# A change to a kernel

A Trainium2 kernel in raw Bass. Each change is traced through the code before it is run; then its result is given, and at the end why.

## The inputs

From the reference program:

~~~python
D_MODEL = 1024
BATCH = 1
SEQ = 1024
DEPTH = 1
DEC_BATCH = 8
DEC_SEQ = 8
PAST_LEN = 4096
PAGE_SIZE = 128
A_HEADS = 6
A_HEAD_DIM = 64
A_WIDTH = A_HEADS * A_HEAD_DIM
DECAY_LORA = 64
ICLR_LORA = 64
GATE_LORA = 128
A_COLS = 3 * A_WIDTH + DECAY_LORA + ICLR_LORA + GATE_LORA
B_HEADS = 6
B_NOPE_DIM = 64
B_ROPE_DIM = 32
B_V_DIM = 64
B_WIDTH = B_HEADS * B_V_DIM
KV_RANK = 256
ROPE_BASE = 10000.0
B_COLS = B_HEADS * (B_NOPE_DIM + B_ROPE_DIM) + KV_RANK + B_ROPE_DIM
Q_BLOCK = 128
C_GROUPS = 4
C_GROUP_DIM = 64
C_WIDTH = C_GROUPS * C_GROUP_DIM
POOL_WINDOWS = (2, 4, 8, 16)
POOL_PREFIX = 15
IN_COLS = A_COLS + B_COLS + C_WIDTH
D_FF = 2816
CONV_WIDTH = 3
NORM_EPS = 1e-6
GN_EPS = A_HEAD_DIM * 1e-5
kernel_name = 'hymba_rwkv7_mla_pool_convglu_step'
~~~

The reference program's inputs, by name, type and shape:

~~~text
x_prompt: float32 [1, 1024, 1024]
x_sample: float32 [8, 8, 1024]
cache_kv_latent: float32 [1, 320, 128, 256]
cache_k_rope: float32 [1, 320, 128, 32]
page_table: int32 [8, 32]
state_wkv: float32 [1, 8, 6, 64, 64]
state_shift: float32 [1, 8, 1408]
state_pool: float32 [1, 8, 15, 256]
state_conv: float32 [1, 8, 2, 2816]
norm_mix_g: float32 [1, 1024]
w_in: float32 [1, 1024, 2528]
mu_shift: float32 [1, 1408]
decay_w0: float32 [1, 384]
decay_w2: float32 [1, 64, 384]
iclr_a0: float32 [1, 384]
iclr_a2: float32 [1, 64, 384]
gate_g2: float32 [1, 128, 384]
k_k: float32 [1, 384]
k_a: float32 [1, 384]
r_k: float32 [1, 6, 64]
lnx_w: float32 [1, 384]
lnx_b: float32 [1, 384]
kv_norm_g: float32 [1, 256]
w_uk: float32 [1, 256, 6, 64]
w_uv: float32 [1, 256, 6, 64]
pool_w: float32 [1, 4, 64, 64]
pool_scale: float32 [1, 256]
w_out: float32 [1, 1024, 1024]
norm_ffn_g: float32 [1, 1024]
w_up: float32 [1, 1024, 5632]
conv_w: float32 [1, 3, 2816]
conv_b: float32 [1, 2816]
w_down: float32 [1, 2816, 1024]
norm_final_g: float32 [1024]
~~~

## The kernel

This version passes the check below. Parts that the changes do not touch are left out, as marked.

~~~python
from contextlib import ExitStack
import numpy as np
import concourse.bass as bass
from concourse import mybir
ALU = mybir.AluOpType
ACT = mybir.ActivationFunctionType
AX_X = mybir.AxisListType.X
AX_XY = mybir.AxisListType.XY
F32 = mybir.dt.float32
F32R = mybir.dt.float32r
I32 = mybir.dt.int32
P = 128
# ... lines 13 to 51 left out
for _name, _n in (("ident", P), ("ones", P), ("head_ones", P), ("rot", P), ("keep_p", P), ("keep_s", P),
# ... lines 53 to 56 left out
NCONST = sum(n for _, n in CONST.values())
def constants():
# ... lines 59 to 64 left out
    put("ident", s == t)
# ... lines 66 to 89 left out
    put("rope_of", 16.0 * (i[:, None] // 16 % 2 == np.arange(2)[None]))
    put("head_sel", (i[:, None] // HD == np.arange(2)[None]))
    pos = np.concatenate([np.arange(SEQ), NPAGE * PAGE + np.tile(np.arange(TS), NB)]).astype(f)
    inv = (f(10000.0) ** (-np.arange(0, ROPE, 2, dtype=f) / f(ROPE))).astype(f)
    ang = (pos[:, None] * inv[None]).astype(f)
    rope = np.stack([np.tile(np.cos(ang).T, (8, 1)), np.tile(np.sin(ang).T, (8, 1))], 1).astype(f)
    fresh = np.ones((P, TPAD), f)
    fresh[:, 0:SEQ:CHUNK] = 0.0
    fresh[:, SEQ::TS] = 0.0
    key = np.arange(NS)
    row = np.arange(P)
    seq = np.arange(NB // 2)[None, :] + NB // 2 * (row[:, None] // HD)
    new = (key // TS == seq[:, :, None]) & (key % TS <= row[:, None, None] % TS)
    newmask = np.where(new, 0.0, NEG).astype(f).reshape(P, NB // 2 * NS)
    heads = np.zeros((P, 3, 32 + P), f)
    for m in range(3):
        for half in range(2):
            heads[HD * half:HD * half + HD, m, 2 * m + half] = 1.0
            heads[2 * m + half:96:32, m, 32 + HD * half:32 + HD * half + HD] = 1.0
    return {"c_heads": heads, "c_const": c, "c_rope": rope, "c_fresh": fresh, "c_newmask": newmask}
def build(nc, I, outs, upto="all"):
    (y_prompt, y_sample, kv_p, kr_p, wkv_p, shift_p, pool_p, conv_p, kv_s, kr_s, wkv_s, shift_s, pool_s,
     conv_s) = outs
    ctx = ExitStack()
    with ctx:
        def sb(name, words, dt=F32, parts=P):
            return ctx.enter_context(nc.sbuf_tensor(name, [parts, words], dt))
        stage_sems = []
        def sem(name):
            stage_sems.append(nc.alloc_semaphore(name))
            return stage_sems[-1]
        YR = 6
        s_po, s_wo, s_co = (nc.alloc_semaphore(n) for n in ("pool_shift_out", "states_out", "history_out"))
        s_nat = nc.alloc_semaphore("rows_out")
        s_y = [nc.alloc_semaphore(f"final_out{i}") for i in range(YR)]
        s_xo = [nc.alloc_semaphore(f"x_spilled{i}") for i in range(3)]
        w_in_sem, s_w, s_wu = ([nc.alloc_semaphore(f"{n}{i}") for i in range(k)]
                               for n, k in (("w_in_in", 2), ("w_out_in", 2), ("w_ffn_in", 3)))
        def new_stage():
            nc.clear_and_free_semaphores(list(stage_sems))
            stage_sems.clear()
            nc.all_engine_barrier()
        banks8 = ctx.enter_context(nc.psum_tensor("bank", [P, 8 * 512], F32))
        PS = [banks8[:, 512 * i:512 * (i + 1)] for i in range(8)]
        R0 = 0
        RA = R0 + KD * T
        RS = RA + KD * T
        RC = RS + A_TILES * TPAD
        RW = RC + (NCONST + 7) // 8 * 8
        RM = RW + 4 * KD * P
        RK_ = RM + 1632
        WORK = 15296
        arena = sb("arena", RK_ + WORK)
        base = 16512
        def lay(name, word, words, dt=F32):
            assert word % 8 == 0 and word + words <= RK_ + WORK, (name, word, words)
            return nc.alloc_sbuf_tensor_at(name, [P, words], dt, offset=base + 4 * word)
        res = lay("residualT", R0, KD * T)
        actA = lay("mixedT", RA, KD * T)
        sT_ = lay("rwkv_streamsT", RS, A_TILES * TPAD)
        con = lay("constants", RC, NCONST)
        wring = lay("weight_ring", RW, 4 * KD * P)
        small = lay("small", RM, 1632)
        work = lay("work", RK_, WORK)
        xT = res[:, :].rearrange("p (k t) -> p k t", k=KD)
        mixT = actA[:, :].rearrange("p (k t) -> p k t", k=KD)
        sT = sT_[:, :].rearrange("p (m t) -> p m t", m=A_TILES)
        spill = nc.dram_tensor("residual_spill", (P, KD, T), F32, kind="Internal").ap()
        def tiled(ap, k=KD):
            return ap.rearrange("p (k t) -> p k t", k=k)
        def split_pair(name, word_hi, word_lo, words, k):
            hi, lo = lay(name + "_hi", word_hi, words, F32R), lay(name + "_lo", word_lo, words, F32R)
            return tiled(hi[:, :], k), tiled(lo[:, :], k)
        def product(pe, out, w, x, first, last):
            pe.matmul(out, w[0], x[0], start=first, stop=False)
            pe.matmul(out, w[1], x[0], start=False, stop=False)
            return pe.matmul(out, w[0], x[1], start=False, stop=last)
# ... lines 167 to 172 stand in the diff
            assert at[0] <= 1632, at
            return small[:, at[0] - n:at[0]]
        vecs = piece(NVEC + 2)[:, 0:NVEC]
        shiftT = piece(A_TILES * NB).rearrange("p (m b) -> p m b", m=A_TILES)
        lnx = piece(6)
        pool_words = piece(2 * 120)
        poolT = pool_words.rearrange("p (m q) -> p m q", m=2)
        key_heads = pool_words[:, 0:96].rearrange("p (m c) -> p m c", m=3)
        rope_at = pool_words[:, 96:128].bitcast(I32).rearrange("p (x g) -> p x g", x=NB // 2)
        convT = piece(FT * 16).rearrange("p (m q) -> p m q", m=FT)
        stat = piece(32)
        epsc = piece(4)
        ckv_new = piece(RANK + ROPE)[0:NS, :]
        new_t = piece(RANK + ROPE)[0:NS, :]
        halves = piece(12)
        shift_out = piece(9 * A_TILES).rearrange("p (j m) -> p j m", m=A_TILES)
        def vec(name, k):
            return vecs[:, VEC[name][0] + k:VEC[name][0] + k + 1]
        def chain(eng, signal):
            count = [0]
            def link(ins):
                count[0] += 1
                ins.then_inc(signal, 1)
                eng.wait_ge(signal, count[0])
            return link
        class Carve:
            def __init__(self, base=0):
                self.at = base
            def take(self, n):
                self.at += n
                assert self.at <= WORK, self.at
                return work[:, self.at - n:self.at]
        xn = split_pair("normedT", R0, RA, KD * T, KD)
        XR = A_TILES * TPAD - 3 * D
        xraw = [sT_[:, XR + i * D:XR + (i + 1) * D].rearrange("p (k t) -> p k t", k=KD) for i in range(3)]
        w_in_raw = [tiled(work[:, WORK - (2 - i) * KD * P:][:, 0:KD * P]) for i in range(2)]
        c_hi = sem("norm_hi")
        STATES_AT = 4
        cw = Carve()
        XS = 4
        xin = [cw.take(D) for _ in range(XS)]
        xsc = [cw.take(D) for _ in range(2)]
        sq_junk = cw.take(D)
        g_rows = cw.take(D)
        vrows = cw.take(P)
        shrows = cw.take(A_COLS)
        cvrows = cw.take(DFF)
        plrows = cw.take(CW)
        s_const, s_vec, s_st, s_g = sem("consts_in"), sem("vectors_in"), sem("states_in"), sem("gain_in")
        s_x = [sem(f"x_in{i}") for i in range(XS)]
        x_sq, x_rt, x_rs, x_sc = sem("x_squared"), sem("x_root"), sem("x_recip"), sem("x_scaled")
        t_raw, t_nrm, c_nrm = sem("raw_turned"), sem("norm_turned"), sem("norm_copied")
        c_raw = [sem(f"raw_copied{j}") for j in range(2)]
        t_vec, c_vec, t_st, c_st = sem("vec_turned"), sem("vec_copied"), sem("state_turned"), sem("state_copied")
        s_eps = sem("eps_set")
        def rows_of(i):
            return P if i < TT - 1 else NS
        with nc.Block() as block:
            def copy_raw(eng_copy, eng, i, j):
                n = rows_of(i)
                eng.wait_ge(t_raw, i + 1)
                if i >= 3:
                    eng.wait_ge(s_xo[i % 3], 16 * (i // 3))
                eng_copy(xraw[i % 3][:, 4 * j:4 * j + 4, 0:n],
                         tiled(PS[4 * (i % 2) + j][:, :], 4)[:, :, 0:n]).then_inc(c_raw[j], 1)
            def spill_x(sp, i):
                n = rows_of(i)
                for j in range(2):
                    sp.wait_ge(c_raw[j], i + 1)
                sp.dma_start(spill[:, :, i * P:i * P + n], xraw[i % 3][:, :, 0:n]).then_inc(s_xo[i % 3], 16)
            def norm_hi(act, i):
                n = rows_of(i)
                act.wait_ge(t_nrm, i + 1)
                for j in range(2):
                    nc.scalar.copy(xn[0][:, 4 * j:4 * j + 4, i * P:i * P + n],
                                   tiled(PS[4 * (i % 2) + 2 + j][:, :], 4)[:, :, 0:n]).then_inc(c_hi, 1)
# ... lines 249 to 256 left out
            def _(sp):
                for i in range(TT):
# ... lines 259 to 265 left out
                    if i == 0:
                        sp.dma_start(con[:, :], I["c_const"]).then_inc(s_const, 16)
# ... lines 268 to 338 left out
            def _(pe):
                def turn_states():
                    pe.wait_ge(c_nrm, 2 * STATES_AT)
                    pe.wait_ge(s_vec, 16 * len(VEC))
                    pe.transpose(PS[6][:, 0:NVEC], vrows[0:NVEC, :], ident[0:NVEC, 0:NVEC]).then_inc(t_vec, 1)
                    pe.wait_ge(s_st, 80)
                    pe.wait_ge(c_vec, 1)
                    for m in range(A_TILES):
                        pe.transpose(PS[6][:, 128 + NB * m:128 + NB * m + NB], shrows[0:NB, m * P:(m + 1) * P],
                                     ident[0:NB, 0:NB])
                    for m, n in enumerate((126, 120)):
                        pe.transpose(PS[6][:, 216 + 126 * m:216 + 126 * m + n], plrows[0:n, m * P:(m + 1) * P],
                                     ident[0:n, 0:n])
                    for m in range(FT):
                        last = pe.transpose(PS[7][:, 16 * m:16 * m + 16], cvrows[0:16, m * P:(m + 1) * P],
                                            ident[0:16, 0:16])
                    last.then_inc(t_st, 1)
                pe.wait_ge(s_const, 16)
                for i in range(TT):
                    n = rows_of(i)
                    for which, (src, b0) in enumerate(((xin[i % XS], 0), (xsc[i % 2], 2))):
# ... lines 360 to 370 left out
                        for k in range(KD):
                            bank = PS[4 * (i % 2) + b0 + k // 4]
                            last = pe.transpose(bank[:, (k % 4) * P:(k % 4) * P + n], src[0:n, k * P:(k + 1) * P],
                                                ident[0:n, 0:n])
# ... lines 375 to 422 left out
        with nc.Block() as block:
# ... lines 424 to 452 left out
            def _(act):
                in_hi(act, 0)
                for i, (cols, (kind, j)) in enumerate(tiles):
# ... lines 456 to 470 left out
                    for c, (t0, n) in enumerate(CH):
                        g = 3 * i + c
                        act.wait_ge(proj_mm, g + 1)
                        bank = PS[g % 8]
                        k = min(n, SEQ - t0)
                        ins = nc.scalar.copy(p_seq[0:m, t0:t0 + k], bank[0:m, 0:k])
                        if c == 2:
                            src = bank[0:m, k:k + NS]
# ... lines 479 to 581 left out
        with nc.Block() as block:
# ... lines 583 to 668 left out
            def _(pe):
# ... lines 670 to 674 left out
                for q, src in enumerate((po_p, po_s[:, 0:120], po_s[:, 120:240], shift_out)):
# ... lines 676 to 678 left out
                    pe.transpose(PS[6][0:n, q * P:q * P + P], src, ident).then_inc(po_t, 1)
# ... lines 680 to 719 left out
                for i in range(TT):
# ... lines 721 to 724 left out
                    for k in range(2):
                        pe.transpose(PS[6 + i % 2][0:n, k * P:(k + 1) * P], ckv[:, k, i * P:i * P + n], ident)
                    pe.transpose(PS[6 + i % 2][0:n, 256:288], rp[64:96, 1, i * P:i * P + n],
                                 ident[64:96, 64:96]).then_inc(n_t, 1)
# ... lines 729 to 826 left out
        with nc.Block() as block:
# ... lines 828 to 847 left out
            def _(pool):
# ... lines 849 to 863 left out
                for q in range(NQ):
                    for f in range(2):
# ... lines 866 to 869 left out
                        nc.gpsimd.tensor_scalar(diag[f], ident, stat_a[:, 3, it:it + 1], None, ALU.mult
# ... lines 871 to 878 left out
            def _(pe):
# ... lines 880 to 885 left out
                def keys(m):
                    take(("keys", m))
                    for half, b in enumerate(banks_of["keys", m]):
                        for k in range(2):
                            for f in range(2):
                                h = 2 * m + f
                                last = pe.matmul(PS[b][HD * f:HD * f + HD, :], w_uk[:, k, h * HD:(h + 1) * HD],
                                                 ckv[:, k, 512 * half:512 * half + 512], start=(k == 0),
                                                 stop=(k == 1), skip_group_check=True)
# ... lines 895 to 910 left out
                def turn(u):
                    q, b0 = units[u]
                    for f in range(2):
# ... lines 914 to 917 left out
                        for b in range(min(4, pairs[q][1] + 1 - b0)):
                            last = pe.transpose(PS[4 + f][:, b * P:(b + 1) * P],
                                                prob[it % 3][:, (b0 + b) * P:(b0 + b + 1) * P], ident)
                        last.then_inc(p_t[f], 1)
                def values(u):
# ... lines 923 to 929 left out
                    for b in range(b0, min(b0 + 4, i + 1)):
                        for f in range(2):
                            h = 2 * m + f
                            last = pe.matmul(out[HD * f:HD * f + HD, 0:P], vnat[:, b, h * HD:(h + 1) * HD],
                                             probT[2 * (u % 2) + f][:, (b - b0) * P:(b - b0 + 1) * P],
                                             start=(b == 0), stop=(b == i), skip_group_check=True)
                    if u == units_of[q][-1]:
                        pe.wait_ge(p_diag, 2 * q + 2)
                        for f in range(2):
                            last = pe.matmul(out[HD * f:HD * f + HD, P:2 * P], ones[:, 0:HD], diag[f], start=True,
                                             stop=True, skip_group_check=True)
# ... lines 941 to 957 left out
            def _(dve):
                def softmax_max(it):
                    (m, i), f = pairs[it // 2], it % 2
                    w = (i + 1) * P
                    bank = [PS[b] for b in banks_of["item", it]]
                    dve.wait_ge(sc_mm, it + 1)
                    own = bank[-1][:, (i % 4) * P:(i % 4) * P + P]
                    dve.tensor_tensor(own, own, C("causal"), ALU.add).then_inc(sc_masked, 1)
                    n_max = sum(1 + pairs[j // 2][1] // 4 for j in range(it))
                    if w > 512:
                        dve.tensor_reduce(stat_a[:, 0, it:it + 1], bank[0][:, :], AX_X, ALU.max).then_inc(sc_max, 1)
                    dve.wait_ge(sc_masked, it + 1)
                    a = 1 if w > 512 else 0
                    dve.tensor_reduce(stat_a[:, a, it:it + 1], bank[a][:, 0:w - 512 * a], AX_X,
# ... lines 972 to 1063 left out
        with nc.Block() as block:
# ... lines 1065 to 1093 left out
            def _(pe):
                for m in range(3):
                    for k in range(2):
                        pe.transpose(PS[7 - m][:, k * P:(k + 1) * P],
                                     w_uk[:, k, m * P:(m + 1) * P], ident).then_inc(wu_t, 1)
# ... lines 1099 to 1181 left out
        with nc.Block() as block:
# ... lines 1183 to 1215 left out
            def _(pe):
                def rope_scores(x, both):
                    for q in range(4):
                        rows = slice(32 * q, 32 * q + 32)
                        for f in range(2):
                            keys = both[rows, :, ROPE_T:].rearrange("p n (t f c) -> p f n t c", t=8, f=2)[:, f]
                            out = PS[q][HD * f:HD * f + HD, 0:2 * P]
                            last = pe.matmul(out.rearrange("p (n r c u) -> p n u r c", n=2, r=4, u=2),
                                             q_blk[rows, KB - 1, x, f, :], keys, start=False, stop=True,
                                             skip_group_check=True)
                    return last
                def new_token_scores():
                    for x in range(NX):
                        for b in range(KB):
                            for q in range(2):
                                rows = slice(32 * q, 32 * q + 32)
                                for f in range(2):
                                    last = pe.matmul(PS[4 + q][HD * f:HD * f + HD, 32 * x:32 * x + 32],
                                                     q_blk[rows, b, x, f, :], new_t[rows, 32 * b:32 * b + 32],
                                                     start=(b == 0), stop=(b == KB - 1), skip_group_check=True)
                    last.then_inc(h_mm, 1)
                def turn_new_weights():
                    pe.wait_ge(h_exp, NX)
                    pe.wait_ge(p_rn0, 1)
                    for x in range(NX):
                        last = pe.transpose(PS[6][0:NS, x * P:(x + 1) * P], pr[:, x * NS:(x + 1) * NS], ident)
                    last.then_inc(h_t, 1)
                def new_token_values():
                    pe.wait_ge(h_cp, 1)
                    for x in range(NX):
                        pe.matmul(PS[7 - x // 2][:, x % 2 * RANK:(x % 2 + 1) * RANK], prT[0:NS, x * P:(x + 1) * P],
                                  ckv_new[:, 0:RANK], start=True, stop=True).then_inc(h_o, 1)
                def dscores(s):
                    x, g = steps[s]
                    if s >= 1:
                        pe.wait_ge(dp_exp, s)
                    a, b_ = (j % NK for j in loads_of(s))
                    pe.wait_ge(k_t, max(loads_of(s)) + 1)
                    both = key_t[:, a:b_ + 1:b_ - a]
                    for b in range(KB - 1):
                        for q in range(4):
                            rows = slice(32 * q, 32 * q + 32)
                            for f in range(2):
                                out = PS[q][HD * f:HD * f + HD, 0:2 * P]
                                keys = both[rows, :, f * 4 * RANK:(f + 1) * 4 * RANK]
                                keys = keys.rearrange("p j (r c) -> p j r c", r=4)[:, :, :, 32 * b:32 * b + 32]
                                pe.matmul(out.rearrange("p (j r c) -> p j r c", j=2, r=4), q_blk[rows, b, x, f, :],
                                          keys, start=(b == 0), stop=False, skip_group_check=True)
                    rope_scores(x, both).then_inc(ds_mm, 1)
                def turn_weights(s):
                    pe.wait_ge(dp_exp, s + 1)
                    if s >= 1:
                        pe.wait_ge(dp_cp, s)
                    for r in range(8):
                        last = pe.transpose(PS[4 + r // 4][:, (r % 4) * P:(r % 4 + 1) * P],
                                            pr[:, r * P:(r + 1) * P], ident)
                    last.then_inc(dp_t, 1)
                def dvalues(s):
                    x, g = steps[s]
                    bank = PS[6 + s % 2]
                    pe.wait_ge(dp_cp, s + 1)
                    if s == 0:
                        pe.wait_ge(h_acc, 2)
                    if s >= 2:
                        pe.wait_ge(d_acc, s - 1)
                    for n in range(2):
                        j = x * NG + 2 * g + n
                        at_ = loads_of(s).index(j) * 512
                        for r in range(4):
                            for f in range(2):
                                rows = kslot[2 * (j % NL) + f]
                                col = at_ + r * P + HD * f
                                last = pe.matmul(bank[HD * f:HD * f + HD, 0:RANK], prT[:, col:col + HD],
                                                 rows[:, r * RANK:(r + 1) * RANK], start=(n == 0 and r == 0),
                                                 stop=(n == 1 and r == 3), skip_group_check=True)
                        last.then_inc(do_mm, 1)
                def turn_joined(x):
                    pe.wait_ge(j_ready, x + 1)
                    for k in range(2):
                        last = pe.transpose(PS[5][:, k * P:(k + 1) * P],
                                            o_nat[:, x, k * P:(k + 1) * P], ident)
                    last.then_inc(j_t, 1)
                new_token_scores()
                pe.wait_ge(s_kh, 16)
                for m in range(3):
                    pe.wait_ge(p_kk, m + 1)
                    for c in range(3):
                        last = pe.matmul(PS[7][32 * c:32 * c + 32, 0:384], key_heads[:, m],
                                         key_sq[m][:, 384 * c:384 * c + 384], start=(m == 0), stop=(m == 2),
                                         skip_group_check=True)
                last.then_inc(pss_mm, 1)
                for s in range(NSTEP):
                    x, g = steps[s]
                    dscores(s)
                    if g == 1 and x >= 1:
                        pe.wait_ge(dp_cp, s)
                        turn_joined(x - 1)
                    if s >= 1:
                        dvalues(s - 1)
                    if g == 1 and x >= 1:
                        pe.wait_ge(j_cp, x)
                    if s == 0:
                        turn_new_weights()
# ... lines 1319 to 1325 stand in the diff
                    r = HD * (h % 2)
                    for k in range(2):
                        rhs = by_half(o_t[:, k], h)
# ... lines 1329 to 1334 stand in the diff
                    if j >= NK:
                        dve.wait_ge(ds_mm, step_of(j - NK) + 1)
                    for f in range(2):
                        at_ = f * 4 * RANK
                        dve.wait_ge(s_k[f][j % NL], 16 * (j // NL + 1))
                        dve.transpose(key_t[:, j % NK, at_:at_ + 4 * RANK], kslot[2 * (j % NL) + f])
                    dve.wait_ge(s_kr2[j % NL], 16 * (j // NL + 1))
                    dve.transpose(key_t[:, j % NK, ROPE_T:], krr[j % NL]).then_inc(k_t, 1)
                def new_tokens_max():
                    dve.wait_ge(h_mm, 1)
                    dve.tensor_tensor(new_scores, new_scores, newmask.rearrange("p x (q c) -> p x q c", q=2), ALU.add
                                      ).then_inc(h_mask, 1)
                    dve.wait_ge(h_mask, 1)
                    dve.tensor_reduce(run[:, :, 0], new_scores, AX_XY, ALU.max, negate=True).then_inc(h_run, 1)
                def new_token_parts():
                    dve.wait_ge(h_exp, NX)
                    dve.tensor_copy(total[:, :, 0], sums[:, :, 0]).then_inc(d_sum, 1)
                    for i in range(2):
                        dve.wait_ge(h_o, 2 * i + 2)
                        dve.tensor_copy(o_nat[:, 2 * i:2 * i + 2].rearrange("p x c -> p (x c)"), PS[7 - i]
                                        ).then_inc(h_acc, 1)
                def softmax_max(s):
                    x, g = steps[s]
                    dve.wait_ge(ds_mm, s + 1)
                    dve.tensor_reduce(neg_mx[:, x, g + 1:g + 2], scores_of(s), AX_XY, ALU.max, negate=True
                                      ).then_inc(ds_max, 1)
                    dve.wait_ge(ds_max, s + 1)
                    dve.wait_ge(h_run, 1)
                    if g >= 1:
                        dve.wait_ge(ds_run, s)
                    dve.tensor_tensor(run[:, x, g + 1:g + 2], run[:, x, g:g + 1], neg_mx[:, x, g + 1:g + 2], ALU.min
                                      ).then_inc(ds_run, 1)
                def add_part(s):
                    x, g = steps[s]
                    o = o_nat[:, x, :]
                    w = fade[:, x, g + 1:g + 2]
                    dve.wait_ge(do_mm, parts_done(s))
                    dve.wait_ge(dp_fade, s + 1)
                    dve.wait_ge(h_acc, 2)
                    if g >= 1:
                        dve.wait_ge(d_acc, s)
                    dve.scalar_tensor_tensor(out=o, in0=o, scalar=w, in1=PS[6 + s % 2][:, 0:RANK], op0=ALU.mult,
                                             op1=ALU.add).then_inc(d_acc, 1)
                    dve.wait_ge(d_sum, s + 1)
                    dve.scalar_tensor_tensor(out=total[:, x, g + 1:g + 2], in0=total[:, x, g:g + 1], scalar=w,
                                             in1=sums[:, x, g + 1:g + 2], op0=ALU.mult, op1=ALU.add).then_inc(d_sum, 1)
                    if g == LAST:
                        dve.wait_ge(d_sum, s + 2)
                        dve.reciprocal(tot[:, x:x + 1], total[:, x, g + 1:g + 2]).then_inc(j_rec, 1)
                        dve.wait_ge(d_acc, s + 1)
                        dve.wait_ge(j_rec, x + 1)
                        dve.tensor_scalar(o, o, tot[:, x:x + 1], None, ALU.mult).then_inc(j_ready, 1)
                dve.wait_ge(s_nm, 16)
                for j in range(2):
                    turn_keys(j)
                new_tokens_max()
                dve.wait_ge(pss_mm, 1)
                dve.tensor_scalar(norms[0:96], PS[7][0:96, 0:384], 1e-24, None, ALU.max).then_inc(p_rn0, 1)
                dve.tensor_scalar(halves[:, 0:6], vecs[:, VEC["decay_w0"][0]:VEC["decay_w0"][0] + 6], 0.5, None,
                                  ALU.mult)
                k_a = vecs[:, VEC["k_a"][0]:VEC["k_a"][0] + 3]
                dve.tensor_scalar(halves[:, 6:9], k_a, 0.5, None, ALU.mult)
                dve.tensor_scalar(halves[:, 9:12], k_a, -0.5, 1.0, ALU.mult, ALU.add)
                for s in range(NSTEP):
                    following = [j for j in range(2 * s + 2, 2 * s + 4) if j < len(loads)]
                    for j in following[:1]:
                        turn_keys(j)
                    softmax_max(s)
                    if s == 0:
                        new_token_parts()
                    for j in following[1:]:
                        turn_keys(j)
                    if s >= 1:
                        add_part(s - 1)
                    if s == 1:
                        dve.wait_ge(p_rt, 1)
# ... lines 1411 to 1480 left out
        (s_fr, n_mm, z_mm, p_tw, p_dve, p_ex, p_go, b_mm, b_cp) = (
# ... lines 1482 to 1488 left out
        with nc.Block() as block:
            def spread_bank(m, c):
                return PS[(6, 7, 5)[c] if m == 0 else c]
            @block.sync
            def _(sp):
                sp.dma_start(fresh, I["c_fresh"]).then_inc(s_fr, 16)
            @block.scalar
            def _(act):
                def lora(m, w, dst):
                    for c, (t0, n) in enumerate(tch):
                        act.wait_ge(z_mm, 6 * m + 3 * w + c + 1)
                        nc.scalar.activation(dst[:, t0:t0 + n], PS[3 * w + c][:, 0:n], ACT.Tanh, scale=0.5,
                                             bias=halves[:, 3 * w + m:3 * w + m + 1]).then_inc(p_tw, 1)
                def decay_gates(m):
                    x = lgs[m % 2]
                    if m >= 2:
                        act.wait_ge(p_dve, m - 1)
                    lora(m, 0, x)
                    act.wait_ge(p_tw, 6 * m + 3)
                    nc.scalar.activation(x, x, ACT.Identity, bias=ones[:, 0:1]).then_inc(p_t1, 1)
                def key_gates(m):
                    if m >= 2:
                        act.wait_ge(p_go, m - 1)
                    lora(m, 1, icls[m % 2])
                    act.wait_ge(p_tw, 6 * m + 6)
                    nc.scalar.activation(k2s[m % 2], icls[m % 2], ACT.Identity, scale=halves[:, 6 + m:7 + m],
                                         bias=halves[:, 9 + m:10 + m]).then_inc(p_k2, 1)
                def decays(m):
                    if m >= 2:
                        act.wait_ge(p_go, m - 1)
                        act.wait_ge(p_pool, m - 1)
                    act.wait_ge(p_dve, m + 1)
                    nc.scalar.activation(decs[m % 2], cums[m % 2], ACT.Exp, scale=DECAY / 2).then_inc(p_ex, 1)
                    nc.scalar.activation(dis[m % 2], cums[m % 2], ACT.Exp, scale=-DECAY / 2).then_inc(p_ex, 1)
                decay_gates(0)
                for m in range(3):
                    key_gates(m)
                    decays(m)
                    if m < 2:
                        decay_gates(m + 1)
            @block.gpsimd
            def _(pool):
                for m in range(3):
                    pool.wait_ge(p_ex, 2 * m + 1)
                    nc.gpsimd.tensor_tensor(AR[:, m, :, 1], tiles3(sT[:, m]), tiles3(decs[m % 2]), ALU.mult
                                            ).then_inc(p_pool, 1)
            @block.tensor
            def _(pe):
                def gates(m, w):
                    rows = slice(64 * w, 64 * w + 64)
                    for c, (t0, n) in enumerate(tch):
                        if m >= 1:
                            pe.wait_ge(p_tw, 6 * (m - 1) + 3 * w + c + 1)
                        if (m, w, c) == (0, 1, 2):
                            pe.wait_ge(b_cp, 3)
                        if (m, w) == (2, 0):
                            pe.wait_ge(b_cp, 6 + c + 1)
                        pe.matmul(PS[3 * w + c][:, 0:n], w2[rows, m * P:(m + 1) * P], sT[rows, 9, t0:t0 + n],
                                  start=True, stop=True).then_inc(z_mm, 1)
                def norms_spread(m):
                    for c, (t0, n) in enumerate(tch):
                        if m >= 1:
                            pe.wait_ge(p_tw, 6 * m + c + 1)
                        rows = slice(32 * c, 32 * c + 32)
                        pe.matmul(spread_bank(m, c)[:, 0:n], heads_in[rows, m, 32:], norms[rows, 0:n], start=True,
                                  stop=True).then_inc(n_mm, 1)
                def bonus_sums(m, c):
                    t0, n = CH[c]
                    if m == 0 or c == 2:
                        pe.wait_ge(b_cp, 6 * m + 4 if c == 2 else c + 1)
                    else:
                        pe.wait_ge(b_cp, 6 * m)
                    pe.matmul(PS[6 + c % 2][:, 0:n], C("head_ones"), prod[:, t0:t0 + n], start=True,
                              stop=True).then_inc(b_mm, 1)
                pe.wait_ge(s_w2, 48)
                pe.wait_ge(s_hd, 16)
                gates(0, 0)
                norms_spread(0)
# ... lines 1567 to 1577 stand in the diff
                        gates(2, 1)
            @block.vector
            def _(dve):
                link = chain(dve, p_ch)
                def of_chunks(ap, w):
                    return ap.rearrange("p (c t) -> p c t", t=w)
                def scan(m):
                    dve.wait_ge(p_t1, m + 1)
                    if m >= 2:
                        dve.wait_ge(p_ex, 2 * (m - 1))
                    dve.tensor_tensor_scan(cums[m % 2], fresh, lgs[m % 2], 0.0, ALU.mult, ALU.add).then_inc(p_dve, 1)
                def keys_normed(m):
                    for c, (t0, n) in enumerate(tch):
                        dve.wait_ge(n_mm, 3 * m + c + 1)
                        dve.scalar_tensor_tensor(out=kkn[:, t0:t0 + n], in0=sT[:, 3 + m, t0:t0 + n],
                                                 scalar=vec("k_k", m), in1=spread_bank(m, c)[:, 0:n],
                                                 op0=ALU.mult, op1=ALU.mult).then_inc(b_cp, 1)
                    dve.wait_ge(b_cp, 6 * m + 3)
                def bonus_product(m):
                    k2 = k2s[m % 2]
                    dve.wait_ge(p_k2, m + 1)
                    dve.tensor_tensor(k2, k2, sT[:, 3 + m], ALU.mult).then_inc(p_kk2, 1)
                    dve.wait_ge(p_kk2, m + 1)
                    if m >= 1:
                        dve.wait_ge(b_mm, 3 * m)
                    dve.scalar_tensor_tensor(out=prod, in0=sT[:, m], scalar=vec("r_k", m), in1=k2, op0=ALU.mult,
                                             op1=ALU.mult).then_inc(p_prod, 1)
                def erase_keys(m):
                    dec = decs[m % 2]
                    dve.wait_ge(p_ex, 2 * m + 1)
                    dve.tensor_copy(dc[:, m, 0:nch], dec[:, CHUNK - 1:SEQ:CHUNK])
                    dve.tensor_copy(dc[:, m, nch:], dec[:, SEQ + TS - 1:T:TS])
                    x = AR[:, m, 0:TT - 1, 0].rearrange("p i (c t) -> p i c t", t=CHUNK)
                    y, d = (z[:, 0:SEQ].rearrange("p (i c t) -> p i c t", i=TT - 1, t=CHUNK) for z in (kkn, dec))
                    for c in range(2):
                        dve.scalar_tensor_tensor(out=x[:, :, c, 1:], in0=y[:, :, c, 1:], scalar=-1.0,
                                                 in1=d[:, :, c, :CHUNK - 1], op0=ALU.mult, op1=ALU.mult)
                    dve.tensor_scalar(x[:, :, :, 0], y[:, :, :, 0], -1.0, None, ALU.mult)
                    x = of_chunks(AR[:, m, TT - 1, 0], TS)
                    y, d = (of_chunks(z[:, SEQ:TPAD], TS) for z in (kkn, dec))
                    dve.scalar_tensor_tensor(out=x[:, :, 1:], in0=y[:, :, 1:], scalar=-1.0, in1=d[:, :, :TS - 1],
                                             op0=ALU.mult, op1=ALU.mult)
                    dve.tensor_scalar(x[:, :, 0], y[:, :, 0], -1.0, None, ALU.mult)
                def write_keys(m):
                    dve.wait_ge(p_ex, 2 * m + 2)
                    dve.tensor_tensor(sT[:, 3 + m], k2s[m % 2], dis[m % 2], ALU.mult)
                    dve.wait_ge(p_pool, m + 1)
                    dve.scalar_tensor_tensor(out=sT[:, m], in0=icls[m % 2], scalar=0.5, in1=dis[m % 2], op0=ALU.mult,
                                             op1=ALU.mult).then_inc(p_go, 1)
                def bonus(m):
                    for c, (t0, n) in enumerate(CH):
                        dve.wait_ge(b_mm, 3 * m + c + 1)
                        dve.tensor_tensor(mixT[:, m, t0:t0 + n], PS[6 + c % 2][:, 0:n],
                                          sT[:, 6 + m, t0:t0 + n], ALU.mult).then_inc(b_cp, 1)
                dve.wait_ge(s_fr, 16)
                for m in range(3):
                    keys_normed(m)
                    if m == 0:
                        scan(0)
                    bonus_product(m)
                    link(dve.scalar_tensor_tensor(out=icls[m % 2], in0=icls[m % 2], scalar=1.0, in1=kkn, op0=ALU.add,
                                                  op1=ALU.mult))
                    erase_keys(m)
                    if m < 2:
                        scan(m + 1)
                    write_keys(m)
                    bonus(m)
                dve.wait_ge(p_go, 3)
        if upto == "operands":
            return
        new_stage()
        at3 = [0]
        def rr(n):
            at3[0] += n
            assert at3[0] <= KD * T
            return res[:, at3[0] - n:at3[0]]
# ... lines 1654 to 1706 left out
        for i, what, _ in all_ops:
# ... lines 1708 to 1751 left out
        def by_chunk(pe, bank, left, right):
            for h in range(H):
                for c in range(2):
                    r = rows_c(c)
                    last = pe.matmul(bank[r, h * HD:(h + 1) * HD], left[r, h, 0:HD], right(r, h), start=True,
                                     stop=True, skip_group_check=True)
            return last
        def product_of(pe, i, what, k, banks):
            z = strands[i % 2]
            b = banks[0]
            if what == "nat":
                for m in range(3):
                    t0 = i * P - (NS if (i, k) == (NPT_, 2) else 0)
                    x = AR[:, m, i, 0] if k == 0 else sT[:, 3 * (k - 1) + m, t0:t0 + P]
                    last = pe.transpose(b[:, m * P:(m + 1) * P], x, ident)
                return last
            if what in ("NQ", "MP"):
                for m in range(3):
                    for f in range(2):
                        for c in range(2):
                            r, t = rows_c(f), slice(HD * c, HD * c + HD)
                            x = sT[r, m + (3 if what == "MP" else 0), i * P + HD * c:i * P + HD * c + HD]
                            last = pe.matmul(banks[f][rows_c(c), m * P:(m + 1) * P].rearrange("p (w t) -> p w t", w=2),
                                             x, AR[r, m, i, :, t], start=True, stop=True, skip_group_check=True)
# ... lines 1776 to 1812 left out
            if what == "AP":
# ... lines 1814 to 1820 left out
                for j in range(3):
                    for c in range(2):
                        r = rows_c(c)
                        last = pe.matmul(b[r, j * P:(j + 1) * P], left[r, 3 * k + j], z.am[r, 3 * k + j], start=True,
                                         stop=True, skip_group_check=True)
                return last
            if what == "CH":
# ... lines 1828 to 1834 left out
                for h in range(H):
                    r, m = head(h)
                    last = pe.matmul(b[r, m * HD:(m + 1) * HD], z.gts[r, k, m], states[r, q % 4, m], start=False,
                                     stop=True, skip_group_check=True)
                return last
            if what == "S":
# ... lines 1841 to 1847 left out
                for h in range(H):
                    r, m = head(h)
                    last = pe.matmul(b[r, m * HD:(m + 1) * HD], states[r, q % 4, m], z.rt[r, k, m], start=False,
                                     stop=True, skip_group_check=True)
# ... lines 1852 to 1858 left out
            for m in range(3):
                for part in range(1 if what in ("RT", "G") else 2):
                    for c in range(2):
                        for f in range(2):
# ... lines 1863 to 1871 left out
                            last = pe.matmul(banks[c][rows_c(f), m * HD:(m + 1) * HD], left, right,
                                             start=(m == 0 and part == 0), stop=what in ("RT", "G"),
                                             skip_group_check=True)
# ... lines 1875 to 2004 left out
        with nc.Block() as block:
# ... lines 2006 to 2018 left out
            def _(pe):
                def pair(what, m):
# ... lines 2021 to 2028 left out
                    if what == 0:
                        for h, r in two:
                            last = pe.matmul(b[r, 0:NS], zs.wu[:, h, 0:HD], ident[:, 0:NS], start=True, stop=True,
                                             skip_group_check=True)
                    elif what == 1:
                        pair_taken(pe, (0, m))
                        for h, r in two:
                            pe.matmul(b[r, 0:NS], zs.wu[:, h, HD:P], ident[:, 0:NS], start=True, stop=False,
                                      skip_group_check=True)
                        for s in range(NB):
                            cols = slice(TS * s, TS * s + TS)
                            for h, r in two:
                                last = pe.matmul(b[r, cols], s0[m][r, s * HD:(s + 1) * HD], wt[r, m, cols],
                                                 start=False, stop=(s == NB - 1), skip_group_check=True)
                    elif what == 2:
                        pe.wait_ge(st_cp, m + 1)
                        for h, r in two:
                            pe.matmul(b[r, 0:NS], zs.wu[:, h, HD:P], zs.oq[:, h, HD:P], start=True, stop=False,
                                      skip_group_check=True)
                        for h, r in two:
                            pe.matmul(b[r, 0:NS], zs.nat_v[:, h * HD:(h + 1) * HD], zs.mp[:, h, HD:P], start=False,
                                      stop=False, skip_group_check=True)
                        for s in range(NB):
                            cols = slice(TS * s, TS * s + TS)
                            for h, r in two:
                                last = pe.matmul(b[r, cols], s0[m][r, s * HD:(s + 1) * HD], zs.rt[r, 0, m, cols],
                                                 start=False, stop=(s == NB - 1), skip_group_check=True)
                    elif what == 3:
                        pair_taken(pe, (1, m))
                        last = pe.transpose(b[0:NS, 0:P], ut[:, m, 0:NS], ident)
                    elif what == 4:
                        pair_taken(pe, (3, m))
                        pe.wait_ge(sm_vm, m + 1)
                        for f, (h, r) in enumerate(two):
                            last = pe.matmul(b[r, :], nat_bk[:, h * HD:(h + 1) * HD],
                                             uv[m][:, f].rearrange("p b v -> p (b v)"), start=True, stop=True,
                                             skip_group_check=True)
                    elif what == "states":
                        pe.wait_ge(sm_new, m + 1)
                        for k in range(4):
                            last = pe.transpose(b[:, k * P:(k + 1) * P], s0[m][:, k * P:(k + 1) * P], ident)
                    else:
                        for k in range(3):
                            last = pe.transpose(b[0:HD, k * P:(k + 1) * P], states[:, nch % 4, k], ident)
                    last.then_inc(sm_mm, 1)
                for n, ops in enumerate(levels(i8)):
# ... lines 2075 to 2078 left out
                    if n == TURN_AT:
                        pe.wait_ge(s_sl, 128)
                        for m in range(3):
                            for q in range(4):
                                last = pe.transpose(PS[4 + m][:, q * P:(q + 1) * P],
                                                    SL[:, q // 2, q % 2, m * P:(m + 1) * P], ident)
# ... lines 2085 to 2153 left out
        with nc.Block() as block:
# ... lines 2155 to 2169 left out
            def _(pe):
# ... lines 2171 to 2186 left out
                def variances(m):
                    for j in range(3 * m, 3 * m + 3):
                        c = jobs[j][1]
                        pe.wait_ge(y_sqd, j + 1)
                        pe.matmul(PS[1][32 * c:32 * c + 32, 0:384], heads_in[:, m, 0:32], ysq[j % 6], start=(m == 0),
                                  stop=(m == 2), skip_group_check=True).then_inc(y_var, 1)
                for m, c in jobs:
                    last = pe.matmul(PS[0][32 * c:32 * c + 32, 0:384], heads_in[:, m, 0:32],
                                     AR[:, m, 3 * c:3 * c + 3, 0], start=(m == 0), stop=(m == 2),
                                     skip_group_check=True)
# ... lines 2197 to 2356 left out
        with nc.Block() as block:
# ... lines 2358 to 2420 left out
            def _(pe):
# ... lines 2422 to 2447 left out
                def sums():
                    for c, (t0, n) in enumerate(CH):
                        pe.wait_ge(n_acc, 3 * (KD - 1) + c + 1)
                        pe.matmul(PS[7][32 * c:32 * c + 32, 0:n], ones[:, 0:32], sqa[:, t0:t0 + n], start=True,
                                  stop=True, skip_group_check=True).then_inc(n_mm, 1)
# ... lines 2453 to 2486 left out
                def turn_history():
                    pe.wait_ge(f_st, FT)
                    flat = gend.rearrange("p j f -> p (j f)")
                    for q, (a, n) in enumerate(((0, 44), (44, P), (44 + P, P), (44 + 2 * P, 96))):
                        last = pe.transpose(PS[7][0:n, q * P:(q + 1) * P], flat[:, a:a + n], ident)
                    last.then_inc(g_t, 1)
                def turn_rows(i):
# ... lines 2494 to 2499 left out
                    for k in range(KD):
                        last = pe.transpose(PS[4 + 2 * (i % 2) + k // 4][0:n, (k % 4) * P:(k % 4 + 1) * P],
                                            xT[:, k, i * P:i * P + n], ident)
# ... lines 2503 to 2762 left out
~~~

## The check

Each version is built for the chip and then run in the instruction-level simulator with its race detector on. The run must end, and the outputs must be finite and agree with the reference within bounds. A version can fail by a data race, a semaphore race, a deadlock, NaN or inf, wrong values, a read of memory that it has not written, or a refusal by the build. The simulator fills memory that was never written with NaN and refuses most reads of bytes that still belong to an earlier tile.

## Change 1, to the kernel above

~~~diff
--- before.py
+++ after.py
@@ -167,6 +167,9 @@
         def C(name):
             return con[:, CONST[name][0]:CONST[name][0] + CONST[name][1]]
         ident, ones = C("ident"), C("ones")
+        def keep_busy(pe, bank, n):
+            for _ in range(n):
+                pe.matmul(bank[:, 0:2 * P], ident, con[:, 0:2 * P], start=True, stop=True, skip_group_check=True)
         at = [0]
         def piece(n):
             at[0] += n
@@ -1319,7 +1322,9 @@
                         new_token_values()
                     turn_weights(s)
                 dvalues(NSTEP - 1)
+                keep_busy(pe, PS[2], 3)
                 turn_joined(NX - 1)
+                keep_busy(pe, PS[2], 3)
                 pe.wait_ge(j_cp, NX)
                 pe.wait_ge(s_uv, 16)
                 for h in range(H):
@@ -1329,6 +1334,7 @@
                         last = pe.matmul(of_sample(PS[h % 2][r:r + HD, (h // 2) * NS:(h // 2 + 1) * NS]),
                                          w_uv2[:, k, h * HD:(h + 1) * HD], rhs, start=(k == 0), stop=(k == 1))
                 last.then_inc(y_mm, 1)
+                keep_busy(pe, PS[2], 6)
             @block.vector
             def _(dve):
                 def turn_keys(j):
@@ -1567,11 +1573,15 @@
                 for m, w in ((0, 1), (1, 0), (1, 1)):
                     gates(m, w)
                 for m in range(3):
+                    pe.wait_ge(b_cp, 6 * m - 1 if m else 2)
+                    keep_busy(pe, PS[7], 5)
                     pe.wait_ge(p_prod, m + 1)
                     bonus_sums(m, 0)
                     bonus_sums(m, 1)
                     if m < 2:
                         norms_spread(m + 1)
+                    pe.wait_ge(b_cp, 6 * m + 4)
+                    keep_busy(pe, PS[6], 1)
                     bonus_sums(m, 2)
                     if m == 0:
                         gates(2, 0)
~~~

### Trace

1. Hunks in order.
   - Hunk 1 defines `keep_busy(pe, bank, n)`: n fp32 matmuls, stationary `ident`, moving `con[:, 0:2 * P]`, output `bank[:, 0:2 * P]`, no increment.
   - Hunk 2 adds three into `PS[2]` after `dvalues(NSTEP - 1)` and three after `turn_joined(NX - 1)`.
   - Hunk 3 adds six into `PS[2]` after the `y_mm` increment.
   - Hunk 4, in the gates block, adds `wait_ge(b_cp, 6 * m - 1 if m else 2)` with five into `PS[7]`, then `wait_ge(b_cp, 6 * m + 4)` with one into `PS[6]`.

2. Are the operands legal? `ident` is [128,128], the moving slice [128,256] and the output 256 fp32 columns, or 1 KiB of a 2 KiB bank. TensorE reads SBUF and writes PSUM. `con` has `ident`, `ones` and more, so it is at least 256 wide, and the load counted by `s_const` fills all of it in the first block. Nothing printed overlays `RC`, and both later blocks still use `ident` or `ones`. The offsets come from a left-out line, but any 256 columns inside `con` are written and finite. Nobody reads the product, so its value is irrelevant.

3. Hunk 2: can bank 2 still be read by ScalarE or VectorE? Scores of step s occupy `PS[0]` to `PS[3]`. Before the added lines, `turn_weights(NSTEP - 1)` has passed `pe.wait_ge(dp_exp, s + 1)`, that is dp_exp >= NSTEP. At a middle step, `dscores(s)` overwrites the same banks after dp_exp >= s, so this count is the release of the scores. The max for the last step feeds `run`, which the exponential needs. The exponential lines are left out, but the release condition is the one visible in `dscores`. No other PE write into bank 2 occurs after `dscores(NSTEP - 1)`, so no later reader could have anything else to fetch there.

4. Does a dummy clear an open group? The Trainium skill's page on PSUM says a `first_mm` matmul clears bits over its bank and written quadrants. Bank 2's score group ended with `start=False, stop=True` in `rope_scores`. `dvalues` groups are in banks 6 and 7, `turn_joined` is in 5, and the `PS[h % 2]` sums are in 0 and 1. None is touched.

5. Hunk 3: `last.then_inc(y_mm, 1)` is attached before the six, so the count is unchanged. Readers of the result take banks 0 and 1. The six have no signal, yet the next writer of bank 2 is `gates(0, 0)` on the same engine, with `start=True`. MATMULs complete in program order, so z_mm reaching 3 also covers them. ScalarE reads bank 2 only after that.

6. Hunk 4 needs the b_cp table. VectorE increments it in program order: `keys_normed(0)` gives 1 (bank 6), 2 (bank 7), 3 (bank 5). `bonus(0)` gives 4 (bank 6), 5 (bank 7), 6 (bank 6). For m=1, keys give 7 to 9 from banks 0 to 2 and bonus 10, 11, 12. For m=2 they give 13 to 15, then 16, 17, 18. It is one producer with ordered increments, so no wait can be met by a different set of them.

7. Five dummies into bank 7. At m=0 the wait is 2, the read by `keys_normed` at c=1. At m=1 it is 5, the `bonus(0)` read at c=1. At m=2 it is 11, the `bonus(1)` read at c=1. Each is exactly the last reader of bank 7; an off-by-one at m=1 would have been 4, but 6-1=5. At that point VectorE may still read bank 6, a different bank. ScalarE reads only `PS[3 * w + c]`, banks 0 to 5.

8. One dummy into bank 6. Waits are 4, 10, 16, each the c=0 bonus read. `bonus_sums(m, 2)` repeats the same wait, then overwrites bank 6 with `start=True`. The c=2 reader waits b_mm >= 3m+3, which follows the dummy on the in-order engine. For bank 7, the c=1 reader waits b_mm 3m+2, also posted after the dummies. Nothing valid is destroyed, because `bonus_sums(m, 1)` comes later.

9. Could the waits lock? At m=1, b_cp 5 needs b_mm 2, posted at m=0. At m=2, 11 needs b_mm 5, posted at m=1. The wait for 6m+4 needs b_mm 3m+1, posted by `bonus_sums(m, 0)` just before. In between, `norms_spread(m + 1)` waits only on p_tw from ScalarE, and it was already ahead of a wait for 6m+4. VectorE reaches `bonus(m)` after p_ex, p_k2 and p_pool, none of which needs PE work from after the new waits: `gates(1, *)` precedes the loop, and `gates(2, *)` serves only m=2. No cycle forms.

10. The riskiest access is the unsignalled write of bank 7 at the head of each m, closed by `pe.wait_ge(b_cp, 6 * m - 1 if m else 2)`. Second is bank 2 after the last step, closed by the dp_exp wait in `turn_weights`. No fault was found. The forecast is that the version will pass, with the remaining doubt in left-out readers of bank 2.

Verdict before the run: it passes the check (chance of passing: 94 in 100).

### Result

The version passed the check. It also gave the right result on a Trainium2 chip.

## Why change 1 passed

A near version failed with a data race:

~~~text
PsumBankConflict: PSUM bank conflict (core 0): PE WRITE(bank) and the earlier DVE READ(bank) both use PSUM bank 7, partitions 0-31, and nothing orders them: the earlier instruction is DVE instruction #721 and engine PE is only synchronized with DVE instructions through #720.
Prior Instruction I-8199 : DVE TensorTensor wait:S[bonus_summed]>=5 out=[dt.float32@mixedT_50_set+1472:[[8704, 128], [1, 384]]] in=[dt.float32@bank_set+3584:[[4096, 128], [1, 384]], dt.float32@rwkv_streamsT_51_set+8448:[[12672, 128], [1, 384]]] op=AluOpType.mult  update:S[bonus_written]++1
[cut]
~~~

From that version to this one:

~~~diff
--- before.py
+++ after.py
@@ -1574,4 +1574,5 @@
                     gates(m, w)
                 for m in range(3):
+                    pe.wait_ge(b_cp, 6 * m - 1 if m else 2)
                     keep_busy(pe, PS[7], 5)
                     pe.wait_ge(p_prod, m + 1)
~~~

The easiest place to break is the unsignalled `keep_busy(pe, PS[7], 5)` at the head of each trip, because `bonus(m)` on VectorE reads bank 7 at c=1. The line that keeps it right is `pe.wait_ge(b_cp, 6 * m - 1 if m else 2)`.

Before the m=2 trip, PE has otherwise waited only for `b_cp` 10, from `pe.wait_ge(b_cp, 6 * m + 4)` at m=1. The m=1, c=1 read of bank 7 posts 11. The near version's message names exactly that read: it waits for `bonus_summed` >= 5, reads `bank_set+3584` (7 * 512), and is DVE #721, while PE is synchronized only through #720. The added wait gives 6 * 2 - 1 = 11 and closes the pair.

At m=0 and m=1 other lines already cover bank 7. `gates(0, 1)` waits for `b_cp` 3 before the loop, and `gates(2, 0)` in trip 0 waits for 7, 8 and 9, past the needed 2 and 5.

The deciding rule is the checker's, in the message: PE and DVE may not both use the same quadrant of one PSUM bank unordered. The Trainium skill's page on PSUM gives the chip's version, per bank and quadrant. The single write to bank 6 follows `b_cp` 6m+4, its last earlier read. On the same in-order engine it precedes the real sum.

The trace in hindsight. The forecast was right. Step 7 decided it, with the table of step 6. Step 9 is false in "`gates(2, *)` serves only m=2": `scan(2)` runs in VectorE's m=1 trip and needs `gates(2, 0)` before `bonus(1)`; that gate is issued in PE's m=0 trip, so no cycle forms. Step 7's "At that point VectorE may still read bank 6" holds only at m=2: `b_cp` has already reached 3 at m=0 and 9 at m=1. Step 2 (width of `con`), step 3 (the exponential's reads) and step 5 (readers of banks 0 and 1, and the next writer of bank 2) rested partly on left-out lines; the pass found no fault there.

To carry over. When filler matmuls are added into a shared PSUM bank, find for each trip the last other-engine read of that bank and the count it posts, and check that PE has waited for that count, since a wait for the previous read can fall one short.
